# A change to a kernel

A Trainium2 kernel in raw Bass. Each change is traced through the code before it is run; then its result is given, and at the end why.

## The inputs

From the reference program:

~~~python
D_MODEL = 1024
BATCH = 1
SEQ = 512
DEPTH = 2
CHUNK = 64
MEM_LEN = 256
N_A_LAYERS = DEPTH // 2
N_B_LAYERS = DEPTH - N_A_LAYERS
MEM_HEADS = 4
MEM_HEAD_DIM = 64
MEM_W = MEM_HEADS * MEM_HEAD_DIM
MAIN_W = D_MODEL - MEM_W
CONV_W = MAIN_W
CONV_K = 3
DIFF_HEAD_DIM = 64
DIFF_HEADS = MAIN_W // (2 * DIFF_HEAD_DIM)
DIFF_QK = DIFF_HEADS * DIFF_HEAD_DIM
ROPE_DIM = DIFF_HEAD_DIM // 4
ROPE_THETA = 500000.0
D_FF = 4 * D_MODEL
Q_BLOCK = 128
EPS = 1e-6
SUBLN_EPS = 1e-5
DEPTH_2 = 1
D_MIX = D_MODEL
CONV_CH = D_MIX // 2
CONV_GROUPS = 8
CONV_WIDTH = 31
SB_HEADS = 8
SB_HEAD_DIM = 64
SB_WIDTH = SB_HEADS * SB_HEAD_DIM
D_FF_2 = int(math.ceil((8 * D_MODEL / 3) / 256) * 256)
IN_COLS = 2 * CONV_CH + 3 * SB_WIDTH
_drawn_inputs = setup_inputs
def setup_inputs(seed=0):
    out = dict(first_inputs(seed))
    for name, value in second_inputs(seed + 1).items():
        if name != "x":
            out[name + "_2"] = value
    return out
def setup_inputs(seed=0):
    import zlib
    import numpy as np
    out = dict(_drawn_inputs(seed))
    spreads = {}
    factors = {'norm_mlp': 3.811,
     'b_q_norm': 8.0,
     'b_subln': 45.368,
     'kv_norm': 5.144,
     'k_norm': 8.0,
     'mem_norm': 8.0,
     'mem_q_norm': 8.0,
     'mem_k_norm': 8.0,
     'conv_b_2': 22.424,
     'conv_ln_g_2': 117.511,
     'conv_ln_b_2': 200.0,
     'g_pre_mix_2': 8.0,
     'attn_norm_g_2': 64.0,
     'g_post_mix_2': 31.494,
     'g_pre_ffn_2': 24.734,
     'g_post_ffn_2': 34.996}
    for name, (base, spread) in spreads.items():
        noise = np.random.default_rng([zlib.crc32(name.encode()), seed]).standard_normal(out[name].shape)
        drawn = base * np.exp(spread * noise) if base else spread * noise
        out[name] = __import__('jax').numpy.asarray(drawn.astype(out[name].dtype))
    for name, factor in factors.items():
        out[name] = (out[name] * factor).astype(out[name].dtype)
    return out
~~~

## The kernel

This version passes the check below. Parts that the changes do not touch are left out, as marked.

~~~python
import itertools
import math
import numpy as np
import concourse.bass as bass
from concourse import mybir
ALU = mybir.AluOpType
ACT = mybir.ActivationFunctionType
AX = mybir.AxisListType
F32 = mybir.dt.float32
F32R = mybir.dt.float32r
BF16 = mybir.dt.bfloat16
T = 512
D = 1024
EPS = 1e-6
SUBLN_EPS = 1e-5
LAM_INIT = 0.8 - 0.6 * math.exp(-0.3)
N_RAW = 4
N_SPLIT = 3
BASE = 16512
NEG = -1e30
COLS = {}
def pack(inp):
    parts, at = [], 0
# ... lines 24 to 48 left out
def constants():
# ... lines 50 to 54 left out
    chunk = np.where(i[None, :] // 64 <= i[:, None] // 64, 0.0, NEG).astype(np.float32)
# ... lines 56 to 64 left out
    def wait_ge(self, sem, value):
        if value > self.met.get(sem.name, 0):
            self.e.wait_ge(sem, value)
            self.met[sem.name] = value
class Chunk:
    def __init__(self, first, ks, n, tiles, at):
        self.first, self.ks, self.n, self.tiles, self.at = first, ks, n, tiles, at
        self.kts = [len(k) for k in ks]
        self.last = first + len(ks) - 1
def build(nc, cols, ins, out):
    sems = {}
    def S(name):
        if name not in sems:
            sems[name] = nc.alloc_semaphore(f"s_{name}")
        return sems[name]
# ... lines 80 to 92 left out
    banks = [nc.alloc_psum_tensor(f"ps{b}", [128, 512], F32) for b in range(8)]
# ... lines 94 to 97 left out
    RAW = [sb([128, 1024]) for _ in range(N_RAW)]
    WH = [sb([128, 1024], F32R) for _ in range(N_SPLIT)]
    WL = [sb([128, 1024], F32R) for _ in range(N_SPLIT)]
    CON = sb([128, 2 * 128 + 64])
# ... lines 102 to 105 left out
    HALF = sb([128, 2])
# ... lines 107 to 112 left out
    IDENT = CON[:, 0:128]
    ONES = CON[:, 128:256]
    def col(name, j=0, n=1):
        return COL[:, cols[name] + j:cols[name] + j + n]
    def region(off=None):
        at = [r_off if off is None else off]
# ... lines 119 to 123 left out
        take.at = at
        return take
    r_end = 229344 - 4096
    SQ = place([128, D], F32, r_end)
# ... lines 128 to 130 left out
    SL, CH = {}, {}
    n_at = [0]
    def slab(parts, r0, kt, gain=None):
        src, at = [], 0
# ... lines 135 to 139 left out
    def chunk(parts, ks, tiles=4, gain=None):
        first = len(slabs)
        for k in ks:
            slab(parts, 128 * k[0], len(k), gain)
        c = Chunk(first, ks, sum(p[2] for p in parts), tiles, n_at[0])
        n_at[0] += tiles - 1
        return c
    def by(per, rows=8):
        return [list(range(k, min(k + per, rows))) for k in range(0, rows, per)]
    W = ins
# ... lines 150 to 155 left out
    for l in range(2):
# ... lines 157 to 159 left out
        else:
# ... lines 161 to 167 left out
            CH["o1", 1] = chunk([(wo, 512, 512)], [[6, 7], [4, 5], [0, 1]])
            CH["o2", 0] = chunk([(wo, 0, 512)], [[0, 1], [2, 3]])
            CH["o2", 1] = chunk([(wo, 512, 512)], [[2, 3]])
        for g in range(4):
            for m in range(8):
                SL["up", l, 8 * g + m] = slab([(W["w_up"][l], (8 * g + m) * 128, 128)], 0, 8)
# ... lines 174 to 181 stand in the diff
    for x in IN_FIRST:
        in_tile(x)
    CH["v2"] = chunk([(w2, 2048, 512)], by(2))
# ... lines 185 to 191 stand in the diff
        for m in range(F0[g], F0[g] + f):
            SL["gt", m] = slab([(W["w_gate_2"][0], m * 128, 128)], 0, 8)
            SL["u2", m] = slab([(W["w_up_2"][0], m * 128, 128)], 0, 8)
        for n in range(2):
            CH["down2", g, n] = chunk([(W["w_down_2"][0][F0[g] * 128:(F0[g] + f) * 128, :], 512 * n, 512)], by(2, f))
# ... lines 197 to 200 left out
        return (S("w_used"), c.last + 1) if t == c.tiles - 1 else (S("n_tile"), c.at + t + 1)
# ... lines 202 to 220 left out
    def attention_steps(slots, u0, every, after=0):
# ... lines 222 to 239 left out
    HEADS = (4, 5, 0, 1, 2, 3)
# ... lines 241 to 247 left out
    for c, buf, at in (("qb", "QB", 13), ("kb", "KB", 29), ("qa", "QA", 45), ("ka", "KA", 61)):
# ... lines 249 to 289 left out
        PLAN_B[85 + t].append(("add", ("o1", 0), t))
        PLAN_B[97 + t].append(("add", ("o1", 1), t))
    CV_GROUPS = [range(0, 10), range(10, 20), range(20, 31)]
# ... lines 293 to 341 stand in the diff
        m.plan = plan
        m.bank6, m.hi, m.one, m.head, m.rope, m.key = {}, {}, {}, {}, {}, {}
        splits = 0
        for step in [s for slot in plan for s in slot]:
# ... lines 346 to 364 left out
    USE = {n: i for i, n in enumerate(
# ... lines 366 to 368 left out
    A.quad, A.after = {}, {}
    for i, a in enumerate(A.head):
        A.quad[a] = i % 2
        A.after[a] = USE[("A",) + list(A.head)[i - 2]] + 1 if i >= 2 else 0
# ... lines 373 to 382 left out
    Y, G = take([128, 2, T]), take([128, 2, T])
# ... lines 384 to 416 left out
    QT = {"QA": (place([128, 4, T], F32R, b_off), place([128, 4, T], F32R, b_off + 8192)),
          "QB": (place([128, 2, T], F32R, b_off + 16384), place([128, 2, T], F32R, b_off + 20480))}
    KT = {"KA": (place([128, 4, T], F32R, b_off + 16384), place([128, 4, T], F32R, b_off + 24576)),
          "KB": (place([128, 2, T], F32R, b_off + 24576), place([128, 2, T], F32R, b_off + 28672))}
    VAh, VAl = place([128, 4, 512], F32R, a_off), place([128, 4, 512], F32R, a_off + 8192)
    CC = [(place([128, T], F32R, a_off + 16384 + 4096 * h), place([128, T], F32R, a_off + 18432 + 4096 * h))
# ... lines 423 to 435 left out
    def values_of(g, kb):
        x, h, _ = heads_of(g)
        hi, lo = (VBh, VBl) if x == "B" else (VAh, VAl)
# ... lines 439 to 453 left out
    CV = take([128, 4, T])
    T4 = take([128, 2, T])
    QKS = take([128, 2, T])
    CWL = take([128, 31])
    CWH = take([128, 31], F32R)
# ... lines 459 to 468 left out
    OQ, TN = SQ[:, 0:512], SQ[:, 512:1024]
    M2h, M2l = Ah, Al
    DH, DL = place([128, 16, 128], F32R, a_off), place([128, 16, 128], F32R, a_off + 16384)
    LNR = HST[:, 16:20]
    take = region()
    F = take([128, 4, D])
# ... lines 475 to 481 left out
    def in_done(x):
        return (S("glu"), GLU.index(int(x[1])) + 1) if x[0] == "v" else (S("in_ev"), EV.index(x) + 1)
    def out_of_7(step):
        kind = step[0]
        if kind == "tile":
# ... lines 487 to 494 stand in the diff
            return S("rs_v"), USE["ln",] + 1
        return S("ln_dve"), 4 if kind == "ln_sub" else 8
    def sync_program(e):
# ... lines 498 to 500 left out
        for i, (parts, kt, n, _, _) in enumerate(slabs):
# ... lines 502 to 505 left out
            dst = RAW[i % N_RAW][:, 0:kt * n].rearrange("p (k c) -> p k c", k=kt)
            for src, c0, c in parts:
                e.dma_start(dst[:, :, c0:c0 + c], src).then_inc(S(f"w_raw{i % N_RAW}"), 16)
# ... lines 509 to 512 left out
    def gpsimd_program(e):
        q = Lane(e)
        TTT = e.tensor_tensor
# ... lines 516 to 547 left out
        def rope(buf, t):
# ... lines 549 to 565 left out
            TTT(x1, x1, tr[:, :, 8:16], ALU.subtract).then_inc(S("roped"), 1)
            TTT(x2, x2, tr[:, :, 0:8], ALU.add).then_inc(S("roped"), 1)
        for slot in B.plan:
            for s in slot:
                if s[0] in ("na", "nb") and s[1:] in B.rope and (s[0] == "na") == (s[1][0] == "Q"):
                    rope(*s[1:])
                elif s[0] == "C":
                    g = s[1]
                    hi, lo = CC[HEADS[g]]
                    q.wait_ge(S("sub_hi"), g + 1)
                    TTT(lo[:, :], OT[:, :], hi[:, :].bitcast(F32), ALU.subtract).then_inc(S("sub_lo"), 1)
        mlp(1)
        for step in PLAN_C:
            if step[0] == "tile" and step[1][0] == "g":
# ... lines 580 to 593 stand in the diff
        e.dma_start(GP[:, :], ins["g_post_mix_2"].broadcast_to([128, D])).then_inc(S("gp"), 16)
        def post(c):
            for t in range(3):
                q.wait_ge(S("post_v"), 8 * c + 2 * t + 2)
                TTT(X[:, t, 512:1024], TF[:, t, 512:1024], X[:, t, 512:1024], ALU.add).then_inc(S("post_pool"), 1)
# ... lines 599 to 601 left out
        e.dma_start(GP[:, :], ins["g_post_ffn_2"].broadcast_to([128, D])).then_inc(S("gp"), 16)
        post(1)
    def tensor_program(e):
        q = Lane(e)
        mm = e.matmul
        at = {"slab": 0}
        def next_slab():
            i = at["slab"]
            at["slab"] += 1
            q.wait_ge(S("w_lo"), 2 * i + 2)
            return i, WH[i % N_SPLIT], WL[i % N_SPLIT]
        def mm3(ps, lh, ll, rh, rl, start, stop, skip=False):
            k = dict(skip_group_check=True) if skip else {}
            mm(ps, lh, rh, start=start, stop=False, **k)
            mm(ps, lh, rl, start=False, stop=False, **k)
            return mm(ps, ll, rh, start=False, stop=stop, **k)
        def no_step(*a):
            pass
        def tile_t(xh, xl, job, bank, free, turn=no_step, step=no_step):
            i, wh, wl = next_slab()
            for k in range(8):
                turn(k)
                q.wait_ge(S("turn_lo"), 8 * JOB[job] + k + 1)
                if k == 0:
                    free()
                m = mm3(banks[bank][:, :], wh[:, k * 128:k * 128 + 128], wl[:, k * 128:k * 128 + 128],
                        xh[:, k, :], xl[:, k, :], k == 0, k == 7)
                if k == 3:
# ... lines 630 to 638 stand in the diff
                    for r, k in enumerate(ks):
                        turn(j, t, r)
                        ready(k)
                        if k == order[0]:
                            free(t)
                        m = mm3(banks[b0 + t][:, 0:n], xh[:, k, a], xl[:, k, a], wh[:, r * n:r * n + n],
                                wl[:, r * n:r * n + n], k == order[0], k == order[-1])
                    if t == c.tiles - 1:
                        m.then_inc(S("w_used"), 1)
                    elif k == order[-1]:
                        m.then_inc(S("n_tile"), 1)
                    if t % 2 == 1:
                        step(2 * j + t // 2)
                    behind(j, t)
        def turned(job):
            return lambda k: q.wait_ge(S("turn_lo"), 8 * JOB[job] + k + 1)
        def turn(src, job, k, ts, last):
# ... lines 656 to 660 left out
        def turn_first(src, job, tiles=4):
# ... lines 662 to 664 left out
        def turn_next(src, job, k, tiles=4):
# ... lines 666 to 669 left out
        def turn_in_chunk(src, job, tiles=4):
# ... lines 671 to 676 left out
        def mem_step(m, kind, *a):
# ... lines 678 to 682 left out
            if kind == "kt":
                l, pr = a
# ... lines 685 to 696 left out
            elif kind == "s":
                u, i, pr = a[0], a[0] // 2, a[0] % 2
# ... lines 699 to 715 left out
            elif kind == "v":
                u, pr = a[0], a[0] % 2
# ... lines 718 to 757 left out
        def into_residual(key, xh, xl, ready, base, b0=(4, 0)):
# ... lines 759 to 770 left out
        def mlp(l, behind=no_step):
# ... lines 772 to 810 left out
        held = []
# ... lines 812 to 860 left out
        def unit_step(kind, *a):
# ... lines 862 to 901 left out
            elif kind == "V":
# ... lines 903 to 907 left out
                ph, pl = PTs[w]
# ... lines 909 to 949 left out
        def v2_slab(j):
            c = CH["v2"]
            _, wh, wl = next_slab()
            for t in range(4):
# ... lines 954 to 959 left out
                if t == 3:
                    m.then_inc(S("w_used"), 1)
                elif j == 3:
                    m.then_inc(S("n_tile"), 1)
        def free_7(step):
            i = IN_7.index(step)
            if i:
                q.wait_ge(*out_of_7(IN_7[i - 1]))
            else:
                q.wait_ge(S("vz_lo"), 4)
        def logits(u):
            z, p = u % 2, u // 2 % 3
            r = slice(64 * z, 64 * z + 64)
# ... lines 973 to 979 stand in the diff
                mm3(zap(z, c), KZh[r, p, 128 * c:128 * c + 128], KZl[r, p, 128 * c:128 * c + 128],
                    QZh[r, p, QS0[c]:T], QZl[r, p, QS0[c]:T], c != 3, False, skip=True)
                m = 256 if c == 3 else 128
                i = mm(zap(z, c)[:, 0:m], IDB[:, :], STB[:, 256 - m:256], start=False, stop=False,
# ... lines 984 to 986 left out
        def between(u):
            z = u % 2
            for half, part in enumerate((SPh, SPl)):
# ... lines 990 to 993 left out
                for b in (3, 2, 1, 0):
                    for c in range(b, 4):
                        lhs = NTRI if c == b else NONE_
                        i = mm(zap(z, b)[:, QS0[c] - QS0[b]:], lhs[:, :], part[:, OFF[c]:OFF[c] + T - QS0[c]],
                               start=False, stop=(c == 3 and half == 1), skip_group_check=True)
            i.then_inc(S("between"), 1)
        def values(u):
            p = u // 2
# ... lines 1002 to 1007 stand in the diff
            i.then_inc(S("values"), 1)
        def conv_group(g):
# ... lines 1010 to 1017 stand in the diff
            m.then_inc(S("cv_used"), 1)
        def block_step(kind, *a):
            step = (kind,) + a
            if step in IN_7:
# ... lines 1022 to 1031 left out
            elif kind == "lg":
                logits(a[0])
            elif kind == "bt":
                between(a[0])
            elif kind == "va":
# ... lines 1037 to 1046 stand in the diff
                for t in range(4):
                    m = e.transpose(banks[7][:, 128 * t:128 * t + 128], TN[:, 128 * t:128 * t + 128], IDENT)
                m.then_inc(S("pair_t"), 1)
            elif kind == "ln_sub":
                for j in range(4):
                    if j == 3:
                        q.wait_ge(S("cv_ev"), len(CV_GROUPS))
# ... lines 1054 to 1057 left out
            elif kind == "ln_var":
                for t in range(4):
                    for j in range(4):
                        q.wait_ge(S("ln_act"), j + 1)
                        m = mm(banks[7][:, 2 * t:2 * t + 2], GL[:, j, 128 * t:128 * t + 128], ONES[:, 0:2], start=j == 0,
                               stop=j == 3)
                m.then_inc(S("ln_ps"), 1)
            elif kind == "ln_mul":
                q.wait_ge(S("rs_n"), 3 * USE["ln",] + 3)
# ... lines 1067 to 1082 stand in the diff
            if n < 4 and g < 2:
                q.wait_ge(S("f_ev"), 8 * g + 4 + n + 1)
            elif n < 4:
                q.wait_ge(S("f_sum"), 4 + n + 1)
# ... lines 1087 to 1102 left out
    def scalar_program(e):
        q = Lane(e)
        act = e.activation
        at = {"hi": 0}
# ... lines 1107 to 1110 left out
        def weights(to):
            for i in range(at["hi"], min(to, NSLAB)):
                _, kt, n, gain, k0 = slabs[i]
                for h in range(2):
                    a = slice(h * kt * n // 2, (h + 1) * kt * n // 2)
                    q.wait_ge(S(f"w_raw{i % N_RAW}"), 16 * raw_loads(i))
                    q.wait_ge(S("w_used"), i - N_SPLIT + 1)
                    g = col(gain, k0 + h) if gain else 1.0
                    act(WH[i % N_SPLIT][:, a], RAW[i % N_RAW][:, a], ACT.Copy, scale=g).then_inc(S("w_hi"), 1)
                at["hi"] = i + 1
# ... lines 1121 to 1133 left out
        def turn(job, dst, gain, k, tiles=4):
# ... lines 1135 to 1141 left out
        def mem_step(m, kind, *a):
# ... lines 1143 to 1155 left out
            elif kind in ("kt", "qt", "t", "o"):
                q.wait_ge(S(p + "b6"), m.bank6[step] + 1)
                if kind == "kt":
                    l, pr = a
                    act(KMh[l][:, pr, :], turns[:, 0:256], ACT.Copy, scale=col(f"memk{l}")).then_inc(S(p + "b6_hi"), 1)
                elif kind == "qt":
                    act(m.q_dst(a[0])[0], turns[:, 0:256].rearrange("p (a b) -> p a b", a=2), ACT.Copy,
                        scale=col(f"memq{m.l}")).then_inc(S(p + "b6_hi"), 1)
# ... lines 1164 to 1169 left out
            elif kind == "x":
                u, i, pr = a[0], a[0] // 2, a[0] % 2
                M = m.MX[:, u % 4, :]
# ... lines 1173 to 1175 left out
                for hh in range(2):
                    sc = 0.125 if m.l == 0 else RQ["QB"][:, i, 4 + 2 * pr + hh:5 + 2 * pr + hh]
                    act(m.EX[:, u % 2, 256 * hh:256 * hh + 256], banks[m.lb + hh][:, 0:256], ACT.Exp,
                        bias=M[:, 2 + hh:3 + hh], scale=sc, accum_out=M[:, 4 + hh:5 + hh]).then_inc(S(p + "exp"), 1)
# ... lines 1180 to 1270 left out
        def unit_step(kind, *a):
# ... lines 1272 to 1309 left out
            elif kind == "rt":
# ... lines 1311 to 1321 left out
                act(hi[:, :, d], banks[B.tb][:, 0:128 * n].rearrange("p (a b) -> p a b", a=n), ACT.Copy,
                    scale=col("qg" if buf[0] == "Q" else "kg")).then_inc(S("mb_b6_hi"), 1)
# ... lines 1324 to 1337 left out
            elif kind == "X":
                u, i = a[0], a[0] % 4
                nk = 128 * (i + 1)
                M = B.MX[:, u % 4, :]
# ... lines 1342 to 1386 left out
        weights(SL["in", "g0"] + 2)
        for k in range(4, 8):
            turn("pre_mix", Ah, "pre_mix", k)
# ... lines 1390 to 1398 stand in the diff
                    j = GATES.index(x)
                    q.wait_ge(*in_done(x))
                    act(T4[:, j % 2, :], T4[:, j % 2, :], ACT.Sigmoid).then_inc(S("sig"), 1)
                    if j == 3:
                        e.preload_act_table_set("natural_log_exp_and_others")
            elif kind == "lo" and a[0] == "v3":
                q.wait_ge(*in_done("v3"))
                act(GLH[:, :], GL[:, 3, :], ACT.Copy).then_inc(S("cv_h"), 1)
            elif kind == "lo" and a[0] in QK:
                x = a[0]
# ... lines 1409 to 1416 stand in the diff
                    act(VZh[:, t, :], banks[4 + t][:, :], ACT.Copy, scale=rms("pre_mix", t, 1)).then_inc(S("vz_hi"), 1)
            elif kind == "lg":
                u = a[0]
# ... lines 1420 to 1422 left out
                    q.wait_ge(S("sb_s"), 3 * u + b + 1)
                    act(LN_[:, ZOF[b]:ZOF[b] + ZN[b]], banks[3 * z + b][:, 0:ZN[b]], ACT.Abs).then_inc(S("sb_abs"), 1)
                q.wait_ge(S("sb_abs"), 3 * u + 3)
# ... lines 1426 to 1447 stand in the diff
                q.wait_ge(S("pair_n"), u // 2 - 1)
                act(OSs[u // 2 % 2][r, :], banks[6][r, :], ACT.Copy).then_inc(S("keep"), 1)
                if u % 2:
# ... lines 1451 to 1469 stand in the diff
                    ACT.Copy).then_inc(S("pair_b"), 1)
            elif kind == "pl":
                p = a[0]
                q.wait_ge(S("pair_n"), p + 1)
                q.wait_ge(S("w_used"), SL["in", "k3"] + 1)
                act(M2h[:, 4 + p, :], TN, ACT.Copy).then_inc(S("pair_hi"), 1)
            elif kind == "ln_sub":
                q.wait_ge(S("tap"), len(TAPS))
                q.wait_ge(S("cv_g"), 1)
                for j in range(4):
                    q.wait_ge(S("ln_dve"), j + 1)
# ... lines 1481 to 1495 stand in the diff
        def f_square(c, n, t):
            q.wait_ge(S("f_ev" if c == 0 else "f_sum"), 4 * n + t + 1 if c == 0 else 8 + 4 * n + t + 1)
            if c == 0 and n == 0 and t == 0:
                q.wait_ge(S("pair_lo"), 4)
            q.wait_ge(S("f_sq"), 8 * c + 4 * n + t)
            act(SQ[:, 0:512], F[:, t, 512 * n:512 * n + 512], ACT.Square,
# ... lines 1502 to 1508 stand in the diff
                weights(c.first + j + 3)
            for t in range(4):
# ... lines 1511 to 1516 stand in the diff
                    rsqrt(("post", 0, t), 1)
        for t in range(2):
            square(X, "pre_ffn", t)
        for k in range(4):
            turn("pre_ffn", Ah, "pre_ffn", k)
# ... lines 1522 to 1527 left out
        def h2_hi(g, m):
            q.wait_ge(S("gate2"), 2 * m + 2)
            q.wait_ge(S("w_used"), (CH["down2", g - 1, 1] if g else CH["out", 1]).last + 1)
            act(Bh[:, m - F0[g], :], T6[:, m % 2, :], ACT.Copy).then_inc(S("h2_hi"), 1)
# ... lines 1532 to 1562 left out
    def vector_program(e):
        q = Lane(e)
        tt, ts, stt = e.tensor_tensor, e.tensor_scalar, e.scalar_tensor_tensor
        at = {"lo": 0}
        def weights(to):
            for i in range(at["lo"], min(to, NSLAB)):
                _, kt, n, gain, k0 = slabs[i]
                for h in range(2):
                    a = slice(h * kt * n // 2, (h + 1) * kt * n // 2)
                    q.wait_ge(S("w_hi"), 2 * i + h + 1)
                    lo, raw, hi = WL[i % N_SPLIT][:, a], RAW[i % N_RAW][:, a], WH[i % N_SPLIT][:, a].bitcast(F32)
                    if gain:
                        stt(lo, raw, col(gain, k0 + h), hi, ALU.mult, ALU.subtract).then_inc(S("w_lo"), 1)
                    else:
                        tt(lo, raw, hi, ALU.subtract).then_inc(S("w_lo"), 1)
                at["lo"] = i + 1
        def rsqrt_a(use, src, n, scale, eps):
            u = USE[use]
            q.wait_ge(S("rs_n"), 3 * (u - 4) + 3)
            ts(SM[:, u % 4, 0:n], src, scale, eps, ALU.mult, ALU.add).then_inc(S("rs_v"), 1)
# ... lines 1583 to 1595 left out
        def turn(job, hi, lo, gain, k, tiles=4):
# ... lines 1597 to 1600 left out
        def mem_step(m, kind, *a):
# ... lines 1602 to 1617 left out
            elif kind in ("kt", "qt", "t", "o"):
                q.wait_ge(S(p + "b6_hi"), m.hi[step] + 1)
                if kind == "kt":
                    l, pr = a
                    stt(KMl[l][:, pr, :], turns[:, 0:256], col(f"memk{l}"), KMh[l][:, pr, :].bitcast(F32), ALU.mult,
                        ALU.subtract).then_inc(S(p + "b6_lo"), 1)
                elif kind == "qt":
                    h, lo = m.q_dst(a[0])
# ... lines 1626 to 1629 left out
                else:
                    h, lo = m.cc(a[0])
                    tt(lo, turns[:, 0:256].rearrange("p (a b) -> p a b", a=2), h.bitcast(F32), ALU.subtract).then_inc(
                        S(p + "b6_lo"), 1)
            elif kind == "s":
                u, i, pr = a[0], a[0] // 2, a[0] % 2
                M = m.MX[:, u % 4, :]
# ... lines 1637 to 1647 left out
            elif kind == "x":
                u = a[0]
                M = m.MX[:, u % 4, :]
                q.wait_ge(S(p + "exp"), 2 * u + 2)
                e.reciprocal(M[:, 6:8], M[:, 4:6]).then_inc(S(p + "recip"), 1)
            elif kind == "v":
                u, i, pr = a[0], a[0] // 2, a[0] % 2
                M = m.MX[:, u % 4, :]
# ... lines 1656 to 1733 left out
        def into_residual(c, n, base, job, behind=None):
# ... lines 1735 to 1752 left out
        def mlp(l, behind=None):
# ... lines 1754 to 1794 left out
        def unit_step(kind, *a):
# ... lines 1796 to 1837 left out
            elif kind == "rt":
# ... lines 1839 to 1841 left out
                hi, lo = (QT if buf[0] == "Q" else KT)[buf]
# ... lines 1843 to 1845 left out
            elif kind == "D":
                u, i = a[0], a[0] % 4
                nk = 128 * (i + 1)
                M = B.MX[:, u % 4, :]
# ... lines 1850 to 1858 left out
                x, _, _ = heads_of(u // 4)
# ... lines 1860 to 1862 left out
            elif kind == "X":
                u = a[0]
                M = B.MX[:, u % 4, :]
# ... lines 1866 to 1875 left out
            elif kind == "T":
                u, i = a[0], a[0] % 4
                c = slice(128 * (i % 2), 128 * (i % 2) + 128)
                hi, lo = PTs[i // 2]
# ... lines 1880 to 1904 left out
        for c, ps in ((1, PTs[0]), (3, PTs[1])):
# ... lines 1906 to 1933 left out
        done = 0
        def taps(n):
            nonlocal done
            for i in range(done, min(done + n, len(TAPS))):
                j, k = TAPS[i]
                done = i + 1
                q.wait_ge(S("glu"), GLU.index(j) + 1)
                q.wait_ge(S("tap"), i)
                if k == 0:
                    ts(CV[:, j, :], GL[:, j, 0:T], col("convw", j), col("convb", j), ALU.mult, ALU.add).then_inc(
                        S("tap"), 1)
                else:
                    stt(CV[:, j, :], GL[:, j, k:k + T], col("convw", 4 * k + j), CV[:, j, :], ALU.mult, ALU.add).then_inc(
# ... lines 1947 to 1953 stand in the diff
                j = GATES.index(x)
                if j >= 2:
                    q.wait_ge(S("glu"), GLU.index(int(GATES[j - 2][1])) + 1)
                tt(T4[:, j % 2, :], ps, RB[:, :], ALU.mult).then_inc(S("in_ev"), 1)
            elif x[0] == "v":
# ... lines 1959 to 1961 left out
                tt(GL[:, int(x[1]), 30:30 + T], ps, T4[:, j % 2, :], ALU.mult).then_inc(S("glu"), 1)
            else:
                i = QK.index(x)
                q.wait_ge(S("qk_lo"), i - 1)
# ... lines 1966 to 1972 stand in the diff
            elif kind == "lo" and a[0] == "v3":
                q.wait_ge(S("cv_h"), 1)
                tt(GLL[:, :], GL[:, 3, :], GLH[:, :].bitcast(F32), ALU.subtract).then_inc(S("cv_g"), 1)
            elif kind == "lo" and a[0] in QK:
                x = a[0]
                i, p = QK.index(x), int(x[1]) % 3
# ... lines 1979 to 1986 stand in the diff
                    stt(VZl[:, t, :], banks[4 + t][:, :], rms("pre_mix", t, 1), VZh[:, t, :].bitcast(F32), ALU.mult,
                        ALU.subtract).then_inc(S("vz_lo"), 1)
            elif kind == "sp":
                u = a[0]
                q.wait_ge(S("sb_l"), u + 1)
# ... lines 1992 to 2010 stand in the diff
            elif kind == "pt":
                p = a[0]
                q.wait_ge(S("pair_t"), p + 1)
                q.wait_ge(S("pair_lo"), p)
                stt(TN, banks[7][:, :], col("attng", p), OSs[p % 2][:, :], ALU.mult, ALU.mult).then_inc(S("pair_n"), 1)
            elif kind == "pl":
                p = a[0]
                q.wait_ge(S("pair_hi"), p + 1)
                tt(M2l[:, 4 + p, :], TN, M2h[:, 4 + p, :].bitcast(F32), ALU.subtract).then_inc(S("pair_lo"), 1)
            elif kind == "ln_sub":
                q.wait_ge(S("ln_ps"), 1)
                for j in range(4):
                    stt(CV[:, j, :], banks[7][:, :], -1.0 / 512, CV[:, j, :], ALU.mult, ALU.add).then_inc(S("ln_dve"), 1)
            elif kind == "ln_var":
                q.wait_ge(S("ln_ps"), 2)
                rsqrt_a(("ln",), banks[7][:, 0:8:2], 4, 1.0 / 512, EPS)
            elif kind == "ln_rs":
                rsqrt_b(("ln",), LNR, 4)
            elif kind == "ln_mul":
# ... lines 2030 to 2039 stand in the diff
        def post(c, t):
            a = FS[:, 2 * t:2 * t + 1]
            b = FS[:, 8 + t:9 + t]
            q.wait_ge(S("f_sq"), 8 * c + 4 + t + 1)
            tt(a, a, FS[:, 2 * t + 1:2 * t + 2], ALU.add).then_inc(S("post_s"), 1)
            q.wait_ge(S("post_s"), 4 * c + (t if c == 0 else 3 * t) + 1)
            if c == 1:
                tt(a, a, rms2("pre_ffn", t, 1), ALU.mult).then_inc(S("post_s"), 1)
# ... lines 2048 to 2050 left out
            q.wait_ge(S("rs_n"), 3 * USE["post", c, t] + 3)
# ... lines 2052 to 2121 left out
def kernel(**inputs):
# ... lines 2123 to 2129 left out
    ins = {n: nc.dram_tensor(f"in_{n}", a.shape, mybir.dt.from_np(a.dtype), kind="ExternalInput").ap()
# ... lines 2131 to 2135 left out
~~~

## The check

Each version is built for the chip and then run in the instruction-level simulator with its race detector on. The run must end, and the outputs must be finite and agree with the reference within bounds. A version can fail by a data race, a semaphore race, a deadlock, NaN or inf, wrong values, a read of memory that it has not written, or a refusal by the build. The simulator fills memory that was never written with NaN and refuses most reads of bytes that still belong to an earlier tile. The race detector takes semaphore waits and drains, with what follows from them, as order. Queue order serves between TensorE's matmuls and transposes, except in the row-tile case below; on another engine it does not order a compute instruction's write after an earlier compute instruction's read, whatever the distance. It also counts as data races, when nothing orders them, two engines on one PSUM bank and 32-partition quadrant, reads included; two matmuls from different row tiles of one tiling mode into one bank and quadrant; and two Pool instructions in which different Q7 cores both read or both write the same 16 partitions, the cores being counted from each operand's start partition. A wait on an engine's compute instruction covers its earlier compute instructions. Most reads of SBUF or PSUM bytes last written under another tensor's name are refused, padding included.

## Change 1, to the kernel above

~~~diff
--- before.py
+++ after.py
@@ -174,8 +174,8 @@
             for n in range(2):
                 CH["down", l, g, n] = chunk([(W["w_down"][l][1024 * g:1024 * g + 1024, :], 512 * n, 512)], by(2))
     w2 = W["w_in_2"][0]
-    IN_FIRST = ["g0", "v0", "g3", "v3", "g1", "v1", "g2", "q0", "k0"]
-    IN_LATER = ["q1", "v2", "k1", "q2", "k2", "q3", "k3"]
+    IN_FIRST = ["g0", "v0", "g3", "v3", "g1", "v1", "g2", "v2", "q0", "k0", "q1", "k1"]
+    IN_LATER = ["q2", "k2", "q3", "k3"]
     IN_COL = {"v": 0, "g": 512, "q": 1024, "k": 1536}
     def in_tile(x):
         SL["in", x] = slab([(w2, IN_COL[x[0]] + 128 * int(x[1]), 128)], 0, 8)
@@ -185,7 +185,7 @@
     for x in IN_LATER:
         in_tile(x)
     for n in range(2):
-        CH["out", n] = chunk([(W["w_out_2"][0], 512 * n, 512)], [[4, 5], [0, 1], [2, 3], [6, 7]])
+        CH["out", n] = chunk([(W["w_out_2"][0], 512 * n, 512)], [[4, 5], [6, 7], [0, 1], [2, 3]])
     FG = (8, 8, 6)
     F0 = (0, 8, 16)
     for g, f in enumerate(FG):
@@ -293,49 +293,57 @@
     TAPS = [(j, k) for j in range(3) for k in range(31)]
     PLAN_C = []
     for n, x in enumerate(IN_FIRST):
-        PLAN_C += [("tile", x), ("lo", x)]
-        PLAN_C += [("taps", 5 if n >= 2 else 0)]
+        PLAN_C += [("tile", x), ("w", SL["in", x] + 3), ("ev", x), ("lo", x), ("taps", 5 if n >= 2 else 0)]
     for j in range(4):
-        PLAN_C += [("v2", j), ("taps", 4)]
+        PLAN_C += [("v2", j), ("w", CH["v2"].first + min(j, 2) + 3), ("taps", 4)]
     PLAN_C += [("v2_out",)]
-    EARLY = {0: [("tile", "q1"), ("lo", "q1")], 4: [("tile", "q3"), ("lo", "q3")]}
-    LATE = {0: [("tile", "v2")], 1: [("tile", "k1"), ("lo", "k1")], 2: [("tile", "q2"), ("lo", "q2")],
-            3: [("tile", "k2"), ("lo", "k2")], 4: [("tile", "k3"), ("lo", "k3"), ("dg", 0)], 5: [("cv", 0), ("dg", 1)],
-            6: [("cv", 1), ("dg", 2)], 7: [("cv", 2)]}
-    for u in range(10):
-        if u < 8:
-            PLAN_C += [("lg", u)]
-        if u == 8:
-            PLAN_C += [("ln_sub",)]
-        if u >= 4 and u % 2 == 0:
-            PLAN_C += [("ps", u // 2 - 2), ("pr", u // 2 - 2)]
-        if u == 9:
-            PLAN_C += [("ln_mul",)]
-        PLAN_C += EARLY.get(u, [])
+    BEHIND = [("tile", x) for x in IN_LATER] + [("cv", g) for g in range(3)] + [("ln_sub",)]
+    for u in range(8):
+        b = BEHIND[u - 1] if u else ("", "")
+        if b[0] == "tile":
+            PLAN_C += [("ev", b[1])]
+        elif b[0] == "cv":
+            PLAN_C += [("co", b[1])]
+        PLAN_C += [("lg", u), ("taps", 2)]
+        if u >= 4:
+            PLAN_C += [("pt" if u % 2 else "ps", u // 2 - 2)]
+        PLAN_C += [("taps", 2)]
+        if u >= 1:
+            PLAN_C += [("bt", u - 1)]
         if u >= 2:
             PLAN_C += [("va", u - 2)]
-        PLAN_C += [("taps", 3)]
-        if u < 8:
-            PLAN_C += [("sp", u)]
-        if 1 <= u <= 8:
-            PLAN_C += [("bt", u - 1)]
-        if u == 8:
-            PLAN_C += [("ln_var",), ("ln_rs",)]
+        PLAN_C += [("sp", u)]
+        if u >= 1:
+            PLAN_C += [("ex", u - 1)]
+        if b[0] == "tile":
+            PLAN_C += [("lo", b[1])]
         if u >= 4 and u % 2 == 0:
-            PLAN_C += [("pt", u // 2 - 2), ("pl", u // 2 - 2)]
-        PLAN_C += [("taps", 3 if u < 7 else 100)]
-        if 1 <= u <= 8:
-            PLAN_C += [("at", u - 1)]
-        PLAN_C += LATE.get(u, [])
-    PLAN_C += [("ln_lo",), ("ps", 3), ("pr", 3), ("pt", 3), ("pl", 3)]
+            PLAN_C += [("pr", u // 2 - 2)]
+        PLAN_C += [("sl", u)]
+        if u >= 1:
+            PLAN_C += [("ah", u - 1), ("at", u - 1)]
+        if u >= 2:
+            PLAN_C += [("kp", u - 2)]
+        PLAN_C += [BEHIND[u]]
+        if u < 5:
+            PLAN_C += [("w", CH["v2"].last + min(u, 3) + 4)]
+        if u >= 4 and u % 2:
+            PLAN_C += [("pl", u // 2 - 2)]
+        PLAN_C += [("taps", 2 if u < 6 else 100)]
+    PLAN_C += [("bt", 7), ("ps", 2), ("va", 6), ("ex", 7), ("pr", 2), ("o", (0, 1, 2)), ("ah", 7), ("at", 7), ("kp", 6),
+               ("ln_var",), ("pt", 2), ("ln_rs",), ("va", 7), ("kp", 7), ("pl", 2), ("ps", 3), ("pr", 3), ("ln_mul",),
+               ("o", (3,)), ("pt", 3), ("silu", 0), ("pl", 3)]
+    for j in range(1, 4):
+        PLAN_C += [("silu", j), ("ll", j - 1)]
+    PLAN_C += [("ll", 3)]
+    PAIR_SUMS = {4: 1, 2: 0, 6: 2}
     EV = [s[1] for s in PLAN_C if s[0] == "tile" and s[1][0] != "v"]
     GLU = [int(s[1][1]) for s in PLAN_C if s[0] == "tile" and s[1][0] == "v"]
     QK = [x for x in EV if x[0] != "g"]
     GATES = [x for x in EV if x[0] == "g"]
     PAIR_NORMS = [("pair", s[1]) if s[0] == "ps" else ("ln",) for s in PLAN_C if s[0] in ("ps", "ln_var")]
     assert PAIR_NORMS == [("pair", s[1]) if s[0] == "pr" else ("ln",) for s in PLAN_C if s[0] in ("pr", "ln_rs")]
-    IN_7 = [s for i, s in enumerate(PLAN_C) if s[0] in ("cv", "ps", "pt", "ln_sub", "ln_var", "ln_mul")
-            or s[0] == "tile" and s[1] in IN_LATER]
+    IN_7 = [s for s in PLAN_C if s[0] in ("cv", "pt", "ln_sub", "ln_var", "ln_mul") or s[0] == "tile" and s[1] in IN_LATER]
     class Mem:
         pass
     def numbered(m, plan, heads0):
@@ -487,8 +495,6 @@
             return in_done(step[1])
         if kind == "cv":
             return S("cv_ev"), step[1] + 1
-        if kind == "ps":
-            return S("rs_v"), USE["pair", step[1]] + 1
         if kind == "pt":
             return S("pair_n"), step[1] + 1
         if kind == "ln_var":
@@ -580,14 +586,21 @@
                 j = GATES.index(step[1])
                 q.wait_ge(S("sig"), j + 1)
                 TTT(T4[:, j % 2, :], T4[:, j % 2, :], RB[:, :], ALU.mult).then_inc(S("sig_r"), 1)
-            elif step[0] == "dg":
-                for k in CV_GROUPS[step[1]]:
-                    if k >= 16:
-                        q.wait_ge(S("cv_used"), 1 + ((k - 16) >= 10))
-                    else:
-                        q.wait_ge(S("w_used"), SL["in", "k3"] + 1)
+            elif step[0] == "cv":
+                taps = CV_GROUPS[step[1]]
+                for part in ([k for k in taps if k < 16], [k for k in taps if k >= 16]):
+                    if not part:
+                        continue
+                    n, k0 = len(part), part[0] % 16
+                    q.wait_ge(S("w_used"), SL["in", "k3"] + 1)
                     q.wait_ge(S("cw"), 2)
-                    e.tensor_scalar(DL[:, k % 16, :], IDENT, CWL[:, k:k + 1], None, ALU.mult).then_inc(S("dl"), 1)
+                    if part[0] >= 16:
+                        q.wait_ge(S("cv_used"), 1 + (part[-1] >= 26))
+                    eye = IDENT.unsqueeze(1).broadcast_to([128, n, 128])
+                    at = slice(part[0], part[-1] + 1)
+                    for dst, w in ((DH, CWH[:, at].bitcast(F32)), (DL, CWL[:, at])):
+                        TTT(dst[:, k0:k0 + n, :], eye, w.unsqueeze(2).broadcast_to([128, n, 128]), ALU.mult).then_inc(
+                            S("diag"), 1)
         q.wait_ge(S("values"), 8)
         q.wait_ge(S("mix_lo"), 4)
         q.wait_ge(S("pair_lo"), 4)
@@ -630,9 +643,11 @@
                     step(0)
             m.then_inc(S("w_used"), 1)
             step(1)
-        def tile_n(c, xh, xl, ready, b0, free, turn=no_step, step=no_step, behind=no_step):
+        def tile_n(c, xh, xl, ready, b0, free, turn=no_step, step=no_step, behind=no_step, done=0):
             n, order = c.n, [k for ks in c.ks for k in ks]
             for j, ks in enumerate(c.ks):
+                if j < done:
+                    continue
                 i, wh, wl = next_slab()
                 for t in range(c.tiles):
                     a = slice(t * 128, t * 128 + 128)
@@ -973,7 +988,7 @@
             q.wait_ge(S("qk_lo"), 2 * (u // 2) + 2)
             q.wait_ge(S("sb_exp"), 3 * (u - 1))
             if u == 0:
-                q.wait_ge(*in_done("k0"))
+                q.wait_ge(*in_done("k1"))
             if u == 1:
                 q.wait_ge(S("vz_lo"), 4)
             for c in range(4):
@@ -1002,6 +1017,8 @@
             q.wait_ge(S("at_lo"), u + 1)
             q.wait_ge(S("vz_lo"), 4)
             q.wait_ge(S("keep"), u)
+            if u in PAIR_SUMS:
+                q.wait_ge(S("rs_v"), USE["pair", PAIR_SUMS[u]] + 1)
             for c in range(4):
                 i = mm3(banks[6][:, QS0[c]:T], VZh[:, c, 128 * p:128 * p + 128], VZl[:, c, 128 * p:128 * p + 128],
                         ATh[:, OFF[c]:OFF[c] + T - QS0[c]], ATl[:, OFF[c]:OFF[c] + T - QS0[c]], c == 0, c == 3)
@@ -1010,8 +1027,7 @@
             taps = CV_GROUPS[g]
             q.wait_ge(S("cv_g"), 1)
             for k in taps:
-                q.wait_ge(S("dh"), k + 1)
-                q.wait_ge(S("dl"), k + 1)
+                q.wait_ge(S("diag"), 8 if g == 2 else 6 if k >= 16 else 2 * g + 2)
                 x = slice(k, k + T)
                 m = mm3(banks[7][:, :], DH[:, k % 16, :], DL[:, k % 16, :], GLH[:, x], GLL[:, x], k == taps[0],
                         k == taps[-1])
@@ -1037,10 +1053,13 @@
                 values(a[0])
             elif kind == "cv":
                 conv_group(a[0])
+            elif kind == "o":
+                out_first(a[0])
             elif kind == "ps":
                 q.wait_ge(S("pair_sq"), a[0] + 1)
+                q.wait_ge(S("keep"), 2 * a[0] + 2)
                 for t in range(4):
-                    m = mm(banks[7][:, 2 * t:2 * t + 2], OQ[:, 128 * t:128 * t + 128], HALF[:, :], start=True, stop=True)
+                    m = mm(banks[6][:, 2 * t:2 * t + 2], OQ[:, 128 * t:128 * t + 128], HALF[:, :], start=True, stop=True)
                 m.then_inc(S("pair_ps"), 1)
             elif kind == "pt":
                 q.wait_ge(S("pair_b"), a[0] + 1)
@@ -1067,16 +1086,31 @@
                 for t in range(4):
                     m = e.transpose(banks[7][:, 128 * t:128 * t + 128], LNR[:, t:t + 1].broadcast_to([128, 128]), IDENT)
                 m.then_inc(S("ln_ps"), 1)
-        for step in PLAN_C:
-            block_step(*step)
         def mixed_ready(k):
             if k < 4:
                 q.wait_ge(S("mix_lo"), k + 1)
             else:
                 q.wait_ge(S("pair_lo"), k - 3)
-        q.wait_ge(S("sb_exp"), 24)
-        tile_n(CH["out", 0], M2h, M2l, mixed_ready, 0, lambda t: None)
-        tile_n(CH["out", 1], M2h, M2l, mixed_ready, 0, lambda t: q.wait_ge(S("f_ev"), t + 1))
+        def out_first(tiles):
+            if not held:
+                held[:] = next_slab()
+            c, (_, wh, wl) = CH["out", 0], held
+            for t in tiles:
+                q.wait_ge(S("sb_exp"), 21 if t < 3 else 24)
+                for r, k in enumerate(c.ks[0]):
+                    mixed_ready(k)
+                    a = slice(128 * t, 128 * t + 128)
+                    m = mm3(banks[t][:, :], M2h[:, k, a], M2l[:, k, a], wh[:, 512 * r:512 * r + 512],
+                            wl[:, 512 * r:512 * r + 512], r == 0, False)
+                if t == 3:
+                    m.then_inc(S("w_used"), 1)
+        held.clear()
+        for step in PLAN_C:
+            block_step(*step)
+        q.wait_ge(S("pair_n"), 4)
+        tile_n(CH["out", 0], M2h, M2l, mixed_ready, 0, lambda t: None, done=1)
+        q.wait_ge(S("keep"), 8)
+        tile_n(CH["out", 1], M2h, M2l, mixed_ready, 4, lambda t: None)
         q.wait_ge(S("pair_lo"), 4)
         turn_first(X, "pre_ffn")
         def ffn_free(g, n):
@@ -1390,9 +1424,10 @@
         rsqrt("pre_mix", 4)
         act(CWH[:, :], COL[:, cols["convw"] + 3:cols["convw"] + 124:4], ACT.Copy).then_inc(S("cw"), 1)
         def block_step(kind, *a):
-            if kind == "tile":
+            if kind == "w":
+                weights(a[0])
+            elif kind == "ev":
                 x = a[0]
-                weights(SL["in", x] + 3)
                 if x == "g0":
                     spread(1)
                 if x[0] == "g":
@@ -1409,8 +1444,6 @@
                 i, p = QK.index(x), int(x[1]) % 3
                 q.wait_ge(*in_done(x))
                 act((QZh if x[0] == "q" else KZh)[:, p, :], QKS[:, i % 2, :], ACT.Copy).then_inc(S("qk_hi"), 1)
-            elif kind == "v2":
-                weights(CH["v2"].first + a[0] + 3)
             elif kind == "v2_out":
                 for t in range(4):
                     q.wait_ge(*tile_of(CH["v2"], t))
@@ -1426,22 +1459,24 @@
                 act(LN_[:, :], LN_[:, :], ACT.Exp, scale=-1.0).then_inc(S("sb_e"), 1)
                 q.wait_ge(S("sb_e"), u + 1)
                 act(LN_[:, :], LN_[:, :], ACT.Ln, bias=1.0).then_inc(S("sb_l"), 1)
-            elif kind == "sp":
+            elif kind == "sl":
                 u = a[0]
                 q.wait_ge(S("sp"), 3 * u + 3)
                 q.wait_ge(S("between"), u)
                 act(SPh[:, :], LN_[:, :], ACT.Copy).then_inc(S("sp_hi"), 1)
-            elif kind == "bt":
+            elif kind == "ex":
                 u = a[0]
                 q.wait_ge(S("at_lo"), u)
                 for b in range(3):
                     q.wait_ge(S("between"), u + 1)
                     act(TT[:, ZOF[b]:ZOF[b] + ZN[b]], banks[3 * (u % 2) + b][:, 0:ZN[b]], ACT.Exp).then_inc(
                         S("sb_exp"), 1)
+            elif kind == "ah":
+                u = a[0]
                 q.wait_ge(S("sb_exp"), 3 * u + 3)
                 q.wait_ge(S("values"), u)
                 act(ATh[:, :], TT[:, :], ACT.Copy).then_inc(S("at_hi"), 1)
-            elif kind == "va":
+            elif kind == "kp":
                 u = a[0]
                 r = slice(64 * (u % 2), 64 * (u % 2) + 64)
                 q.wait_ge(S("values"), u + 1)
@@ -1451,19 +1486,11 @@
                     q.wait_ge(S("keep"), u + 1)
                     q.wait_ge(S("pair_ps"), u // 2)
                     act(OQ, OSs[u // 2 % 2][:, :], ACT.Square).then_inc(S("pair_sq"), 1)
-            elif kind == "dg":
-                for k in CV_GROUPS[a[0]]:
-                    if k >= 16:
-                        q.wait_ge(S("cv_used"), 1 + ((k - 16) >= 10))
-                    else:
-                        q.wait_ge(S("w_used"), SL["in", "k3"] + 1)
-                    act(DH[:, k % 16, :], IDENT, ACT.Copy, scale=col("convw", 4 * k + 3)).then_inc(S("dh"), 1)
-            elif kind == "cv" and a[0] == 0:
+            elif kind == "co" and a[0] == 0:
                 q.wait_ge(S("cv_used"), 1)
                 act(CV[:, 3, :], banks[7][:, :], ACT.Identity, bias=col("convb", 3)).then_inc(S("cv_ev"), 1)
             elif kind == "pr":
                 rsqrt(("pair",) + a, 8)
-            elif kind == "pt":
                 q.wait_ge(S("rs_n"), 3 * USE["pair", a[0]] + 3)
                 q.wait_ge(S("pair_lo"), a[0])
                 act(TN.rearrange("p (a b) -> p a b", a=8), HST[:, 0:8].unsqueeze(2).broadcast_to([128, 8, 64]),
@@ -1481,15 +1508,15 @@
                     act(GL[:, j, 0:T], CV[:, j, :], ACT.Square).then_inc(S("ln_act"), 1)
             elif kind == "ln_rs":
                 rsqrt(("ln",), 4)
-            elif kind == "ln_mul":
-                for j in range(4):
-                    q.wait_ge(S("ln_dve"), j + 5)
-                    act(CV[:, j, :], CV[:, j, :], ACT.Silu, bias=col("lnb", j), scale=col("lng", j)).then_inc(
-                        S("ln_act"), 1)
-                    q.wait_ge(S("ln_act"), j + 5)
-                    q.wait_ge(S("cv_used"), len(CV_GROUPS))
-                    act(M2h[:, j, :], CV[:, j, :], ACT.Copy).then_inc(S("mix_hi"), 1)
-                e.preload_act_table_set("natural_log_exp_and_others")
+            elif kind == "silu":
+                j = a[0]
+                q.wait_ge(S("ln_dve"), j + 5)
+                act(CV[:, j, :], CV[:, j, :], ACT.Silu, bias=col("lnb", j), scale=col("lng", j)).then_inc(S("ln_act"), 1)
+                q.wait_ge(S("ln_act"), j + 5)
+                q.wait_ge(S("cv_used"), len(CV_GROUPS))
+                act(M2h[:, j, :], CV[:, j, :], ACT.Copy).then_inc(S("mix_hi"), 1)
+                if j == 3:
+                    e.preload_act_table_set("natural_log_exp_and_others")
         for step in PLAN_C:
             block_step(*step)
         weights(CH["out", 0].first + 3)
@@ -1502,7 +1529,7 @@
                 accum_out=FS[:, 2 * t + n:2 * t + n + 1]).then_inc(S("f_sq"), 1)
         def f_copy(c, n, t):
             q.wait_ge(*tile_of(c, t))
-            act(F[:, t, 512 * n:512 * n + 512], banks[t][:, :], ACT.Copy).then_inc(S("f_ev"), 1)
+            act(F[:, t, 512 * n:512 * n + 512], banks[4 * n + t][:, :], ACT.Copy).then_inc(S("f_ev"), 1)
         for n in range(2):
             c = CH["out", n]
             for j in range(4):
@@ -1511,6 +1538,7 @@
                 if n == 0 and t == 0:
                     q.wait_ge(S("values"), 8)
                     q.wait_ge(S("mix_lo"), 4)
+                    q.wait_ge(S("pair_lo"), 4)
                 f_copy(c, n, t)
                 f_square(0, n, t)
                 if n == 1:
@@ -1947,7 +1975,6 @@
                         S("tap"), 1)
         def tile_out(x):
             ps = banks[IN_FIRST.index(x) % 4 if x in IN_FIRST else 7][:, :]
-            weights(SL["in", x] + 3)
             q.wait_ge(S("w_used"), SL["in", x] + 1)
             q.wait_ge(S("spread"), 2)
             if x[0] == "g":
@@ -1966,7 +1993,9 @@
                 stt(QKS[:, i % 2, :], ps, 0.125 if x[0] == "q" else 1.0, RB[:, :], ALU.mult, ALU.mult).then_inc(
                     S("in_ev"), 1)
         def block_step(kind, *a):
-            if kind == "tile":
+            if kind == "w":
+                weights(a[0])
+            elif kind == "ev":
                 tile_out(a[0])
             elif kind == "taps":
                 taps(a[0])
@@ -1979,8 +2008,6 @@
                 hi, lo = (QZh, QZl) if x[0] == "q" else (KZh, KZl)
                 q.wait_ge(S("qk_hi"), i + 1)
                 tt(lo[:, p, :], QKS[:, i % 2, :], hi[:, p, :].bitcast(F32), ALU.subtract).then_inc(S("qk_lo"), 1)
-            elif kind == "v2":
-                weights(CH["v2"].first + a[0] + 3)
             elif kind == "v2_out":
                 for t in range(4):
                     q.wait_ge(S("vz_hi"), t + 1)
@@ -1992,19 +2019,21 @@
                 for b in range(3):
                     o = slice(ZOF[b], ZOF[b] + ZN[b])
                     stt(LN_[:, o], banks[3 * (u % 2) + b][:, 0:ZN[b]], 0.0, LN_[:, o], ALU.max, ALU.add).then_inc(S("sp"), 1)
+            elif kind == "sl":
+                u = a[0]
                 q.wait_ge(S("sp_hi"), u + 1)
                 tt(SPl[:, :], LN_[:, :], SPh[:, :].bitcast(F32), ALU.subtract).then_inc(S("sp_lo"), 1)
             elif kind == "at":
                 u = a[0]
                 q.wait_ge(S("at_hi"), u + 1)
                 tt(ATl[:, :], TT[:, :], ATh[:, :].bitcast(F32), ALU.subtract).then_inc(S("at_lo"), 1)
-            elif kind == "cv" and a[0] > 0:
+            elif kind == "co" and a[0] > 0:
                 q.wait_ge(S("cv_used"), a[0] + 1)
                 q.wait_ge(S("cv_ev"), a[0])
                 tt(CV[:, 3, :], banks[7][:, :], CV[:, 3, :], ALU.add).then_inc(S("cv_ev"), 1)
             elif kind == "ps":
                 q.wait_ge(S("pair_ps"), a[0] + 1)
-                rsqrt_a(("pair",) + a, banks[7][:, 0:8], 8, 1.0 / 64, EPS)
+                rsqrt_a(("pair",) + a, banks[6][:, 0:8], 8, 1.0 / 64, EPS)
             elif kind == "pr":
                 q.wait_ge(S("pair_t"), a[0])
                 rsqrt_b(("pair",) + a, HST[:, 0:8], 8)
@@ -2030,10 +2059,10 @@
                 q.wait_ge(S("ln_ps"), 3)
                 for j in range(4):
                     tt(CV[:, j, :], banks[7][:, :], CV[:, j, :], ALU.mult).then_inc(S("ln_dve"), 1)
-            elif kind == "ln_lo":
-                for j in range(4):
-                    q.wait_ge(S("mix_hi"), j + 1)
-                    tt(M2l[:, j, :], CV[:, j, :], M2h[:, j, :].bitcast(F32), ALU.subtract).then_inc(S("mix_lo"), 1)
+            elif kind == "ll":
+                j = a[0]
+                q.wait_ge(S("mix_hi"), j + 1)
+                tt(M2l[:, j, :], CV[:, j, :], M2h[:, j, :].bitcast(F32), ALU.subtract).then_inc(S("mix_lo"), 1)
         for step in PLAN_C:
             block_step(*step)
         weights(CH["out", 0].first + 3)
~~~

### Trace

1. Hunks in order.
 - `IN_FIRST` grows to 12 tiles and `IN_LATER` shrinks to q2, k2, q3, k3. `CH["out"]` takes rows [4,5], [6,7], [0,1], [2,3].
 - `PLAN_C` is rebuilt with `w`, `ev`, `co`, `sl`, `ex`, `ah`, `kp`, `o`, `silu` and `ll`. `IN_7` loses `ps`, and `PAIR_SUMS` is new.
 - Pool builds DH and DL with broadcast products, counted by `diag`.
 - `tile_n` gets `done`. `logits(0)` waits for k1. `values` waits on `rs_v`.
 - `ps` moves from bank 7 to bank 6. `out_first` is new. `CH["out",1]` moves to banks 4-7, and `f_copy` follows with `banks[4 * n + t]`.
 - ScalarE and VectorE branches are split to match the plan, and `f_copy` gains a `pair_lo` wait.

2. Slabs. Let L be `CH["v2"].last`, so q2 to k3 are L+1 to L+4 and out0 begins at L+5. PE takes slabs in that order, with `out_first` taking L+5.
 - The v2 `w` steps reach L+1.
 - u=0 reaches `to`=L+4, so slab L+3 waits `w_used` ≥ L+1, which is v2 finished.
 - u=1 converts L+4, which needs q2. u=2 converts L+5, which needs k2, a tile issued at the end of u=1. u=3 converts L+6, which needs q3. u=4 adds nothing.
 - The later `weights(CH["out", 0].first + 3)` adds L+7, which needs k3.
 Every wait points to PE work earlier in the plan, so there is no cycle.

3. Early tiles. Indices 8 to 11 (q0, k0, q1, k1) land in banks 0 to 3. `logits(0)` waits `in_done("k1")`, which covers the evacuations of all four. `logits(1)` uses banks 3-5 and has `vz_lo` 4. QK alternates q, k, so `qk_lo` ≥ 2·(u//2)+2 still names the right pair. Does q3 overwrite QZ slot 0 while logits 0 and 1 read it? `in_done("q3")` follows `w_used` of q3, which PE issues at the end of u=2, after both. The Trainium skill states that matmuls complete in program order, so this closes.

4. Diagonals. Group 0 gives `diag` 2. Group 1 splits into 10..15 and 16..19, giving 4 and 6. Group 2 is 20..30, giving 8. The consumer waits 2, then 4 and 6, then 8. Taps 16..19 reuse slots 0..3 after `cv_used` 1. Taps 20..30 reuse slots 4..14 after `cv_used` 2. The first parts wait for k3, the last reader of Ah. CWH and CWL are covered by `cw` 2. All Pool operands are in SBUF, as the skill requires for that engine. The counts agree.

5. Attention loop, at u=4.
 - `lg 4` needs `sb_exp` 9, meaning exps 0..2; `ex 2` ran at u=3.
 - `ps 0` waits `keep` 2, from `kp 1` at u=3. `bt 3` uses `sl 3`.
 - `va 2` needs `at_lo` 3 (`at 2`, u=3), `keep` 2 and `rs_v` of pair 0, which VectorE issues at `ps 0` earlier in the same trip.
 - `sl 4` waits `between` 4, from `bt 3`. `ah 3` waits `values` 3, from `va 2`.
 At u=0 and u=1 the missing steps match zero thresholds. At the tail, `bt 7` precedes `ex 7`, and `va 6` precedes `ah 7` and `va 7`. No cycle appears.

6. Bank 6 now has values, keeps and pair sums. Can PE write while VectorE still reads a pair sum? Values 2, 4 and 6 wait for pairs 0, 1 and 2. Pair 3 comes after `va 7`, with `keep` 8. `out 1` reaches bank 6 after `pair_n` 4, a VectorE result later than its pair 3 read. This closes.

7. Bank 7 order is q2, k2, q3, k3, cv0, pt0, cv1, cv2, pt1, ln_sub, ln_var, pt2, ln_mul, pt3. `co 0`, `co 1` and `co 2` come at u=5, 6 and 7, before the next user needs `cv_ev`. ln_var leaves by `rs_v`, and pt2 waits for it. ln_mul waits `pair_n` 3, and pt3 waits `ln_dve` 8. `PAIR_NORMS` reads pair 0, 1, 2, ln, 3 on both sides, so its assertion holds.

8. Pair state. `pr 2` needs `pair_t` 2 and `pair_lo` 2, from `pt 1` and `pl 1` at u=7. ScalarE issues `pl 1` after `ln_sub`, which waits on VectorE's `ln_sub`; that waits only on PE. `kp 6` needs `pair_n` 2, which is there. `silu` waits `cv_used` 3 before overwriting DH's bytes in M2h[:, 0:4], and `ll` waits `mix_hi`.

9. Taps. Ten trips of 5 and four of 4 give 66 of 93. The remaining 27 pass at 6 per u, finishing in u=4, before `ln_sub`. v2 is evicted at index 7, before tap 62.

10. Output chunk. `out_first` opens banks 0-2 at `sb_exp` 21, after the last exp of head 6, and bank 3 at 24. k=4 and 5 need `pair_lo` 1 and 2, already produced. `w_used` rises once at t=3, then `done=1` adds three slabs with start False and stop at k=3, so `n_tile` is unchanged. `out 1` in banks 4-7 has `sb_exp` 24, `keep` 8 and `pair_n` 4. `f_copy` reads the matching banks, and F's overwritten bytes are covered by `values`, `mix_lo` and `pair_lo`.

11. What follows? `turn_first(X, "pre_ffn")` comes after `out 1`. If it transposes tile 0 into one of banks 5-7 while ScalarE still copies later tiles, those accesses collide; the skill makes bank × quadrant sharing an error. ScalarE's `rsqrt(("post", 0, t), 1)` runs per tile, so X[:, 0] may be ready early. The banks and waits of `turn` and `turn_first` are left out, so this stays open. `ffn_free` waits `f_ev` 5..8 for its first four tiles at g=0, later than banks 0-3 now need.

12. No certain fault was found. The riskiest printed access is bank 6 shared by `ps` and `values`, closed by `q.wait_ge(S("rs_v"), USE["pair", PAIR_SUMS[u]] + 1)`. The open risk is the next turn against banks 4-7, a possible data race on unprinted lines. The forecast is a pass, with that reservation.

Verdict before the run: it passes the check (chance of passing: 60 in 100).

### Result

The version failed with a data race.

~~~text
PsumBankConflict: PSUM bank conflict (core 0): PE WRITE(ps7) and the earlier Activation READ(ps7) both use PSUM bank 7, partitions 0-31, and nothing orders them: the earlier instruction is Activation instruction #1146 and engine PE is only synchronized with Activation instructions through #1145.
Prior Instruction I-15479 : ACT Activation wait:S[s_w_used]>=220 out=[dt.float32@sb138_186_set+3584:[[4096, 128], [1, 512]]] in=[dt.float32@ps7_set:[[512, 128], [1, 512]], 0, 1, 0] func=ActivationFunctionType.Copy  update:S[s_f_ev]++1
Current Instruction I-7835 :  PE Matmult out=[dt.float32@ps7_set:[[512, 128], [1, 128]]] in=[dt.float32@sb16_64_set:[[320, 128], [1, 128]], dt.float32@sb1_49_set+384:[[4096, 128], [1, 128]]] start_tensor_calc=True stop_tensor_calc=True is_transpose=True tile_size=(128, 128) tile_position=(0, 0) 
~~~

## Trying a fix

Step 11: PE's `pre_ffn` transpose (I-7835) hits bank 7 unordered with ACT #1146, `f_copy` t=3 raising `f_ev` to 8; PE knows #1145. Waiting `f_ev` 8 frees banks 4-7. Same slip: `4 * n` also moves any other `f_copy` caller, likely `down2`, still in banks 0-3.

~~~diff
--- before.py
+++ after.py
@@ -1113,4 +1113,5 @@
         tile_n(CH["out", 1], M2h, M2l, mixed_ready, 4, lambda t: None)
         q.wait_ge(S("pair_lo"), 4)
+        q.wait_ge(S("f_ev"), 8)
         turn_first(X, "pre_ffn")
         def ffn_free(g, n):
@@ -1530,5 +1531,6 @@
         def f_copy(c, n, t):
             q.wait_ge(*tile_of(c, t))
-            act(F[:, t, 512 * n:512 * n + 512], banks[4 * n + t][:, :], ACT.Copy).then_inc(S("f_ev"), 1)
+            b = 4 + t if c is CH["out", 1] else t
+            act(F[:, t, 512 * n:512 * n + 512], banks[b][:, :], ACT.Copy).then_inc(S("f_ev"), 1)
         for n in range(2):
             c = CH["out", n]
~~~

The eight copies of the two output chunks need only PE work before the new wait, so `f_ev` reaches 8 and no cycle should form. Later copies follow later PE work, so the count stays exact. The bank choice gives every caller other than `CH["out", 1]` its old bank. What remains is a fault hidden behind this one, in unprinted feed-forward lines or in a numeric result; a pass is likely. Chance of passing: 84 in 100.

The patched version passed the check.

The pass confirms that the wait orders the last bank-7 copy before the transpose, though the version was not run on a chip. It cures the race and gives up overlap between late copies and early turns. The bank choice rests on a guessed left-out caller, and no run tested that hunk alone. The forecast's "need only PE work before the new wait" is false: tile 0 also waits VectorE's `mix_lo` 4 and `pair_lo` 4.

## Why change 1 failed

The bank conflict rule decides, and the Trainium skill's PSUM page agrees: a TensorE write and a ScalarE read on one bank and quadrant, if they overlap, raise an error and mostly return wrong data, so a chip is at risk. Before the change chunk 1 used banks 0-3, so its copies never touched bank 7, and `pair_lo` 4 was late enough for that bank's earlier pair work.

The trace in hindsight. Step 11 asked the right question, then left it open, and step 12 forecast a pass with that reservation.

Printed code narrowed it. In the kernel before the change no `f_ev` wait stood between chunk 1's last matmul and `turn_first`. Of PE's printed waits, only `ffn_free` asks for `f_ev` 5 to 8, for its first four tiles. That placement suggests that the turns lay outside banks 0-3, hence in 4-7, where the change put the chunk. The banks and waits of the turns are on left-out lines, and the message names bank 7 alone, so banks 4 to 6 are inferred. `q.wait_ge(S("pair_lo"), 4)` concerns pair results that the chunk itself reads, so it cannot order the copies that follow.

Step 11 also saw that X tile 0 may be ready early, which should have weighed against the pass. Step 10 checked that `f_copy` reads the matching banks for the output chunks alone. `f_copy` takes its chunk as an argument, and `ffn_free` at g = 1 waits `f_ev` 13 to 16, which suggests a caller on left-out lines whose second half also sits in banks 0-3. The message is silent on that.

Other recounted numbers hold: 50 + 16 = 66 taps with 27 left, and the `diag` values 2, 4, 6, 8. The patched version closes the risk that step 11 named.

To carry over. When a chunk moves to other PSUM banks, find the next access by another engine to the same bank and quadrant, read or write, and check that it is ordered after the chunk's evacuation, by its own wait or by what earlier waits imply. A wait chosen for the bank's earlier use need not do so.
